# A change to a kernel

A Trainium2 kernel in Tile for eight cores. Each change is traced through the code before it is run; then its result is given, and at the end why.

## The inputs

From the reference program:

~~~python
D_MODEL = 2048
BATCH = 1
SEQ = 256
DEPTH = 1
POOL_WINDOWS = (2, 4, 8, 16)
POOL_GROUPS = 4
POOL_WIDTH = D_MODEL // 2
POOL_GROUP_DIM = POOL_WIDTH // POOL_GROUPS
GLA_HEADS = 4
GLA_KEY_DIM = D_MODEL // 2
GLA_VALUE_DIM = D_MODEL
GLA_HEAD_K = GLA_KEY_DIM // GLA_HEADS
GLA_HEAD_V = GLA_VALUE_DIM // GLA_HEADS
GLA_GATE_RANK = 16
GLA_GATE_TAU = 16.0
GLA_CHUNK = 64
D_FF = -(-8 * D_MODEL // (3 * 256)) * 256
N_BRANCHES = 2
EPS = 1e-6
IN_SIZES = (POOL_WIDTH, GLA_KEY_DIM, GLA_KEY_DIM, GLA_VALUE_DIM, GLA_GATE_RANK, GLA_VALUE_DIM, N_BRANCHES * D_MODEL)
D_IN = sum(IN_SIZES)
kernel_name = "hybrid_pool_gla_gated_block"
_drawn_inputs = setup_float32
def setup_float32(seed: int = 0) -> dict:
    key = jax.random.key(0)
    ks = jax.random.split(key, 20)
    f32 = jnp.float32
    L = DEPTH
    def nrm(k, shape, fan_in):
        return jax.random.normal(k, shape, f32) * (fan_in ** -0.5)
    def gain(k, shape):
        return 1.0 + 0.05 * jax.random.normal(k, shape, f32)
    return {
        "x": jax.random.normal(ks[0], (BATCH, SEQ, D_MODEL), f32),
        "norm_mix_pre": gain(ks[1], (L, D_MODEL)),
        "w_in": nrm(ks[2], (L, D_MODEL, D_IN), D_MODEL),
        "w_gate_up": nrm(ks[3], (L, GLA_GATE_RANK, GLA_KEY_DIM), GLA_GATE_RANK),
        "b_gate": 0.1 * jax.random.normal(ks[4], (L, GLA_KEY_DIM), f32),
        "w_pool": nrm(ks[5], (L, POOL_GROUPS, POOL_GROUP_DIM, POOL_GROUP_DIM), POOL_GROUP_DIM),
        "pool_scale": gain(ks[6], (L, POOL_WIDTH)),
        "gla_norm": gain(ks[7], (L, GLA_HEAD_V)),
        "w_branch_a": nrm(ks[8], (L, POOL_WIDTH, D_MODEL), POOL_WIDTH),
        "w_branch_b": nrm(ks[9], (L, GLA_VALUE_DIM, D_MODEL), GLA_VALUE_DIM),
        "b_branch_gates": 0.01 * jax.random.normal(ks[10], (L, N_BRANCHES, D_MODEL), f32),
        "w_out": nrm(ks[11], (L, D_MODEL, D_MODEL), D_MODEL),
        "norm_mix_post": gain(ks[12], (L, D_MODEL)),
        "norm_ffn_pre": gain(ks[13], (L, D_MODEL)),
        "w_ffn_gate": nrm(ks[14], (L, D_MODEL, D_FF), D_MODEL),
        "w_ffn_up": nrm(ks[15], (L, D_MODEL, D_FF), D_MODEL),
        "w_ffn_down": nrm(ks[16], (L, D_FF, D_MODEL), D_FF),
        "norm_ffn_post": gain(ks[17], (L, D_MODEL)),
    }
def setup_float32(seed=0):
    import zlib
    import numpy as np
    out = dict(_drawn_inputs(seed))
    spreads = {}
    factors = {'b_gate': 2.943, 'b_branch_gates': 8.0}
    for name, (base, spread) in spreads.items():
        noise = np.random.default_rng([zlib.crc32(name.encode()), seed]).standard_normal(out[name].shape)
        drawn = base * np.exp(spread * noise) if base else spread * noise
        out[name] = __import__('jax').numpy.asarray(drawn.astype(out[name].dtype))
    for name, factor in factors.items():
        out[name] = (out[name] * factor).astype(out[name].dtype)
    return out
def setup_inputs():
    return {k: jnp.asarray(v).astype(jnp.bfloat16) for k, v in setup_float32(0).items()}
~~~

## The kernel

This version passes the check below.

~~~python
import numpy as np
import concourse.bass as bass
from concourse import mybir
C8 = ("core_a", "core_b", "hbm")
F32 = mybir.dt.float32
BF = mybir.dt.bfloat16
I32 = mybir.dt.int32
U8 = mybir.dt.uint8
A = mybir.AluOpType
ACT = mybir.ActivationFunctionType
GROUPS = [list(range(8))]
EPS = 1e-6
D = 2048
P = 128
WINS = (2, 4, 8, 16)
SIZES = (64, 32, 16, 8, 4, 2, 1)
def input_shard_spec():
    return {
        "w_gate_up": (None, None, C8),
        "b_gate": (None, C8),
        "w_pool": (None, ("core_a", "core_b"), None, "hbm"),
        "pool_scale": (None, C8),
        "gla_norm": (None, "hbm"),
        "w_branch_a": (None, None, C8),
        "w_branch_b": (None, None, C8),
        "b_branch_gates": (None, None, C8),
        "w_out": (None, C8, None),
        "w_ffn_gate": (None, None, C8),
        "w_ffn_up": (None, None, C8),
        "w_ffn_down": (None, C8, None),
    }
def _consts():
    import ml_dtypes
    bf = ml_dtypes.bfloat16
    t = np.arange(P)
    cm = np.zeros((P, 9, P), np.float32)
    mk = np.zeros((P, 8, P), np.uint8)
    for l, s in enumerate(SIZES):
        for i in range(P):
            r = (i // (2 * s)) * 2 * s + s - 1
            if i > r:
                cm[r + 1 : i + 1, l, i] = 1
                mk[r - s + 1 : r + 1, l, i] = 1
            else:
                cm[i + 1 : r + 1, l, i] = 1
    cm[:, 7, :] = t[:, None] > t[None, :]
    cm[:, 8, :] = t[:, None] <= t[None, :]
    mk[:, 7, :] = np.eye(P)
    cm /= 16.0
    pool = np.zeros((8, P, 384), np.float32)
    for c in range(8):
        w = WINS[c // 2]
        full = np.zeros((256, 256), np.float32)
        for i in range(256):
            lo = max(i + 1 - w, 0)
            full[lo : i + 1, i] = 1.0 / (i + 1 - lo)
            full[i, i] -= 1.0
        pool[c, :, :256] = full[:128]
        pool[c, :, 256:] = full[128:, 128:]
    b8 = (t[:, None] // 8 == t[None, :] // 8).astype(np.float32)
    ident = np.eye(P, dtype=np.float32)
    return (
        cm.reshape(P, 9 * P).astype(bf),
        mk.reshape(P, 8 * P),
        pool.reshape(8 * P, 384).astype(bf),
        b8,
        ident,
        ident.astype(bf),
    )
def kernel(tc, ins, outs):
    nc = tc.nc
    cm_np, mk_np, pool_np, b8_np, idf_np, idb_np = _consts()
    cm_d = nc.inline_tensor(cm_np, "c_levels")
    mk_d = nc.inline_tensor(mk_np, "c_masks")
    pl_d = nc.inline_tensor(pool_np, "c_pool")
    b8_d = nc.inline_tensor(b8_np, "c_grp")
    idf_d = nc.inline_tensor(idf_np, "c_idf")
    idb_d = nc.inline_tensor(idb_np, "c_idb")
    x = ins["x"][0]
    w_in = ins["w_in"][0]
    out = outs[0][0]
    from contextlib import ExitStack
    with ExitStack() as st:
        sb = st.enter_context(tc.sbuf_pool(name="sb", bufs=1))
        ps = st.enter_context(tc.psum_pool(name="ps", bufs=8))
        st.enter_context(tc.manual_schedule(engines={mybir.EngineType.PE}))
        def bank(dt=F32):
            return ps.tile([P, 512 if dt == F32 else 1024], dt, tag="b", name="bank")
        cnt = [0]
        def sbt(shape, dt=BF, name=None, **kw):
            cnt[0] += 1
            size = int(np.prod(shape[1:])) * (4 if dt in (F32, I32) else 2)
            if name is None and size >= 256:
                kw = {"tag": f"r{size}", "bufs": 5}
            return sb.tile(shape, dt, name=name or f"t{cnt[0]}", **kw)
        def after(inst, *others, sync=True):
            kind = mybir.DependencyClass.Sync if sync else mybir.DependencyClass.NoSync
            for o in others:
                tc.add_manual_dep(
                    inst.ins, o.ins.name,
                    mybir.DependencyInfo(kind, mybir.DependencyReason.DATA), reason="order",
                )
        table = [None]
        since = []
        def use_table(name):
            i = nc.scalar.preload_act_table_set(name)
            after(i, *since, sync=False)
            since.clear()
            table[0] = i
        def act(*args, **kw):
            i = nc.scalar.activation(*args, **kw)
            after(i, table[0], sync=False)
            since.append(i)
            return i
        def rsqrt(dst, ssq, inv_n, n):
            t = sbt([P, n], F32)
            act(t[:], ssq, ACT.Ln, scale=inv_n, bias=epst[:])
            return act(dst, t[:], ACT.Exp, scale=-0.5)
        def newton(dst, ssq, inv_n, n):
            v = sbt([P, n], F32)
            y = sbt([P, n], F32)
            t = sbt([P, n], F32)
            nc.vector.tensor_scalar(v[:], ssq, inv_n, EPS, A.mult, A.add)
            nc.vector.tensor_scalar(
                t[:].bitcast(I32), v[:].bitcast(I32), 1, -1, A.logical_shift_right, A.bitwise_xor
            )
            nc.vector.tensor_tensor(y[:].bitcast(I32), t[:].bitcast(I32), magic[:, 0:n], A.add)
            for it in range(3):
                nc.vector.tensor_tensor(t[:], y[:], y[:], A.mult)
                nc.vector.tensor_tensor(t[:], t[:], v[:], A.mult)
                nc.vector.tensor_scalar(t[:], t[:], -0.5, 1.5, A.mult, A.add)
                nc.vector.tensor_tensor(dst if it == 2 else y[:], y[:], t[:], A.mult)
        def exchange(dst, src, pattern, mode, sizes=None, stream=None):
            with tc.collective(
                replica_groups=GROUPS, shared_outs=[dst], sems=1, stream=stream
            ) as cc:
                (recv,) = cc.sems
                inc = cc.remote_dma_broadcast_einops(
                    dst, src, remote_sem=recv, sizes=sizes, **{mode: pattern}
                )
                cc.wait_inc(recv, inc, acquire=[dst])
            return cc.last_trigger
        queue = []
        def ld(out_, in_, dep=None, depth=4):
            d = nc.sync.dma_start(out=out_, in_=in_, allow_slow_non_contiguous=True)
            if len(queue) >= depth:
                after(d, queue[-depth])
            if dep is not None:
                after(d, dep)
            queue.append(d)
            return d
        pid = nc.sync.partition_id()
        pidv = nc.vector.partition_id()
        gprow = sbt([16, P], BF, "gprow")
        nc.scalar.dma_start(out=gprow[:], in_=ins["norm_mix_pre"][0].rearrange("(a p) -> a p", p=P))
        idb = sbt([P, P], BF, "idb")
        nc.scalar.dma_start(out=idb[:], in_=idb_d[:, :])
        x_sb = [sbt([P, D], BF, f"x{h}", tag="xs", bufs=2) for h in range(2)]
        def load_x(h):
            for u, eng in ((0, nc.scalar), (1, nc.sync)):
                cs = slice(u * 1024, u * 1024 + 1024)
                eng.dma_start(out=x_sb[h][:, cs], in_=x[h * P : (h + 1) * P, cs])
        load_x(0)
        glr_own = sbt([P, 2, 16], BF, "glr_own")
        nc.sync.dma_start(
            out=glr_own[:],
            in_=w_in[bass.ds(pid * 256, 256), 5120:5136].rearrange("(a p) c -> p a c", p=P),
        )
        idf = sbt([P, P], F32, "idf")
        nc.scalar.dma_start(out=idf[:], in_=idf_d[:, :])
        wgu = sbt([33, P], BF, "wgu")
        nc.gpsimd.memset(wgu[:], 0.0)
        nc.scalar.dma_start(out=wgu[0:16, :], in_=ins["w_gate_up"][0])
        nc.scalar.dma_start(out=wgu[32:33, :], in_=ins["b_gate"][:, :])
        def wcol(base, n, tile_, step=4, dep=None):
            for a in range(0, 16, step):
                ld(
                    tile_[:, a : a + step, :],
                    w_in[a * P : (a + step) * P, bass.ds(base + pid * n, n)].rearrange(
                        "(a p) c -> p a c", p=P
                    ),
                    dep,
                )
        wq = sbt([P, 16, P], BF, "wq", tag="wq")
        wcol(1024, P, wq, 8)
        wk = sbt([P, 16, P], BF, "wk", tag="wk")
        wcol(2048, P, wk, 8)
        load_x(1)
        cm = sbt([P, 9, P], BF, "cm")
        ld(cm[:].rearrange("p a b -> p (a b)"), cm_d[:, :])
        wp = sbt([P, 16, P], BF, "wp")
        wcol(0, P, wp, 8)
        plm = sbt([P, 384], BF, "plm")
        ld(plm[:], pl_d[bass.ds(pid * P, P), :])
        mk = sbt([P, 8, P], U8, "mk")
        ld(mk[:].rearrange("p a b -> p (a b)"), mk_d[:, :])
        wv = sbt([P, 16, 256], BF, "wv", tag="wv")
        wcol(3072, 256, wv)
        gnorm = sbt([P, 2], BF, "gnorm")
        ld(gnorm[:], ins["gla_norm"][0].rearrange("(a p) -> p a", p=P))
        pscale = sbt([P, 1], BF, "pscale")
        ld(pscale[:], ins["pool_scale"][0].rearrange("(p o) -> p o", o=1))
        wpool = sbt([P, 2, P], BF, "wpool")
        ld(wpool[:], ins["w_pool"][0, 0].rearrange("(a p) c -> p a c", p=P))
        wr = sbt([P, 16, 256], BF, "wr", tag="wr")
        wcol(5136, 256, wr)
        bgate = sbt([P, 2, 256], BF, "bgate")
        ld(bgate[:], ins["b_branch_gates"][0:1].broadcast_to([P, 2, 256]))
        wg = [sbt([P, 16, 256], BF, f"wg{n}", tag=f"wg{n}") for n in range(2)]
        wcol(7184, 256, wg[0])
        wcol(9232, 256, wg[1])
        wa = sbt([P, 8, 256], BF, "wa", tag="wq")
        wb = sbt([P, 16, 256], BF, "wb")
        wo = sbt([P, 2, D], BF, "wo", tag="wr")
        x_own = sbt([P, 2, 256], BF, "x_own")
        b8 = sbt([P, P], F32, "b8")
        gains = {nm: sbt([P, 256], BF, nm) for nm in ("norm_mix_post", "norm_ffn_pre", "norm_ffn_post")}
        wgu_f = [
            [sbt([P, 16, 256 if jp < 2 else 192], BF, f"w{nm}{jp}") for nm in ("gate", "up")]
            for jp in range(3)
        ]
        wd2 = [sbt([P, 2, D], BF, f"wd{n}", tag=t) for n, t in enumerate(("wv", "wg0", "wg1"))]
        wd = [wd2[j // 2][:, j % 2] for j in range(6)]
        def load_wa(dep=None):
            src = ins["w_branch_a"][0].rearrange("(a p) c -> p a c", p=P)
            for a in range(0, 8, 4):
                ld(wa[:, a : a + 4], src[:, a : a + 4], dep)
        def load_wb(dep=None):
            src = ins["w_branch_b"][0].rearrange("(a p) c -> p a c", p=P)
            for a in range(0, 16, 4):
                ld(wb[:, a : a + 4], src[:, a : a + 4], dep)
        def load_wo(dep=None):
            src = ins["w_out"][0].rearrange("(a p) c -> p a c", p=P)
            for k in range(2):
                for c in range(2):
                    cs = slice(c * 1024, c * 1024 + 1024)
                    ld(wo[:, k, cs], src[:, k, cs], dep)
            ld(b8[:], b8_d[:, :])
            for h in range(2):
                ld(
                    x_own[:, h, :],
                    x[bass.ds(pid * 16 + h * P, 16), :].rearrange("p (f n) -> (p f) n", f=8),
                )
            for nm, g in gains.items():
                ld(g[:], ins[nm][0:1].rearrange("o (f n) -> o f n", f=8).broadcast_to([16, 8, 256]))
        wsrc = [ins[nm][0].rearrange("(a p) c -> p a c", p=P) for nm in ("w_ffn_gate", "w_ffn_up")]
        wd_v = ins["w_ffn_down"][0]
        def load_gu(jp, dep=None):
            lo, n = jp * 256, (256 if jp < 2 else 192)
            for i in range(2):
                for a in range(0, 16, 4):
                    ld(wgu_f[jp][i][:, a : a + 4, :], wsrc[i][:, a : a + 4, lo : lo + n], dep)
        def load_down(dep=None):
            for a in range(5):
                for c in range(2):
                    cs = slice(c * 1024, c * 1024 + 1024)
                    ld(wd[a][:, cs], wd_v[a * P : (a + 1) * P, cs], dep)
            ld(wd[5][0:64, :], wd_v[640:704, :], dep)
        load_wa()
        load_wb()
        epst = sbt([P, 1], F32, "epst")
        nc.vector.memset(epst[:], EPS)
        use_table("natural_log_exp_and_others")
        onesb = sbt([P, 1], BF, "onesb")
        nc.vector.memset(onesb[:], 1.0)
        magic = sbt([P, 8], I32, "magic")
        nc.vector.memset(magic[:], 0x5F3759DF + 1)
        wglr = sbt([P, 8, 2, 16], BF, "wglr")
        exchange(wglr[:], glr_own[:], "R p a c -> S p R a c", "repeat")
        gpf = sbt([P, 16], F32, "gpf")
        pt = bank(BF)
        nc.tensor.transpose(pt[:, 0:16], gprow[:], idb[0:16, 0:16])
        nc.vector.tensor_copy(gpf[:], pt[:, 0:16])
        gnf = sbt([P, 2], F32, "gnf")
        psf = sbt([P, 1], F32, "psf")
        H = range(2)
        hT = [sbt([P, 16, P], BF, f"hT{h}") for h in H]
        rx = [sbt([P, 1], F32, f"rx{h}") for h in H]
        Rb = [sbt([P, P], F32, f"Rb{h}") for h in H]
        V = [sbt([P, 256], BF, f"V{h}") for h in H]
        qT = [sbt([P, P], BF, f"qT{h}") for h in H]
        kT = [sbt([P, P], BF, f"kT{h}") for h in H]
        lsg = [sbt([P, P], BF, f"lsg{h}") for h in H]
        E = [sbt([P, 8, P], BF, f"E{h}") for h in H]
        Yk = [sbt([P, 8, P], BF, f"Yk{h}") for h in H]
        Yq = [sbt([P, 8, P], BF, f"Yq{h}") for h in H]
        pn = [sbt([P, P], BF, f"pn{h}") for h in H]
        pay1 = [sbt([P, 256 + 128 * h], BF, f"pay1{h}") for h in H]
        ev1 = [sbt([P, 8, 256 + 128 * h], BF, f"ev1{h}") for h in H]
        AT = [sbt([P, 128 + 128 * h], BF, f"AT{h}") for h in H]
        dT = [sbt([P, 2, P], BF, f"dT{h}") for h in H]
        sr = [sbt([P, 2, P], F32, f"sr{h}") for h in H]
        gt = [[sbt([P, 256], F32, f"gt{h}{n}") for n in range(2)] for h in H]
        pay2 = [sbt([P, 386], BF, f"pay2{h}") for h in H]
        ev2 = [sbt([P, 8, 386], BF, f"ev2{h}") for h in H]
        rh = [sbt([P, 4], F32, f"rh{h}") for h in H]
        ga = [sbt([P, 256], F32, f"ga{h}") for h in H]
        mb = [sbt([P, 256], BF, f"mb{h}") for h in H]
        mixp = [sbt([P, D], BF, f"mixp{h}", tag="mp", bufs=2) for h in H]
        ev3 = [sbt([P, 8, 256], BF, f"ev3{h}", tag="ev3", bufs=2) for h in H]
        x1 = [sbt([P, 256], F32, f"x1{h}") for h in H]
        h2 = [sbt([P, 256], BF, f"h2{h}") for h in H]
        pay4 = [sbt([P, 2, 8, 16], BF, f"pay4{h}") for h in H]
        ev4 = [sbt([P, 8, 2, 8, 16], BF, f"ev4{h}", tag="xs", bufs=2) for h in H]
        aT = [sbt([P, 6, P], BF, f"aT{h}") for h in H]
        fp = [sbt([P, D], BF, f"fp{h}", tag="mp", bufs=2) for h in H]
        ev5 = [sbt([P, 8, 256], BF, f"ev5{h}", tag="ev3", bufs=2) for h in H]
        ev6 = [sbt([P, 8, 256], BF, f"ev6{h}", tag="ev3", bufs=2) for h in H]
        def log_sigmoid(dst, src, n):
            za = sbt([P, n], F32)
            act(za[:], src, ACT.Abs)
            act(za[:], za[:], ACT.Exp, scale=-1.0)
            act(za[:], za[:], ACT.Ln, bias=1.0)
            nc.vector.scalar_tensor_tensor(dst, src, 0.0, za[:], A.min, A.subtract)
        def prep(h):
            junk = sbt([P, D], BF, f"junk{h}", tag="mp", bufs=2)
            ssx = sbt([P, 1], F32)
            act(junk[:], x_sb[h][:], ACT.Square, accum_out=ssx[:])
            for a in range(0, 16, 4):
                pt = bank(BF)
                for j in range(4):
                    nc.tensor.transpose(
                        pt[:, j * P : (j + 1) * P], x_sb[h][:, (a + j) * P : (a + j + 1) * P], idb[:]
                    )
                nc.vector.tensor_tensor(
                    hT[h][:, a : a + 4, :],
                    pt[:, 0:512].rearrange("p (a t) -> p a t", a=4),
                    gpf[:, a : a + 4].unsqueeze(2).broadcast_to([P, 4, P]),
                    A.mult,
                )
            rsqrt(rx[h][:], ssx[:], 1.0 / D, 1)
        def bcast_r(h):
            rxb = sbt([P, P], F32)
            nc.vector.tensor_copy(rxb[:], rx[h][:].broadcast_to([P, P]))
            b = bank()
            nc.tensor.matmul(b[:, 0:P], rxb[:], idf[:], start=True, stop=True)
            nc.vector.tensor_copy(Rb[h][:], b[:, 0:P])
        def natural(w, n, h):
            b = bank()
            for k in range(16):
                nc.tensor.matmul(b[:, 0:n], hT[h][:, k, :], w[:, k, :], start=(k == 0), stop=(k == 15))
            return b
        def tform(w, lo, h, b, off=0):
            for k in range(16):
                nc.tensor.matmul(
                    b[:, off : off + P], w[:, k, lo : lo + P], hT[h][:, k, :], start=(k == 0), stop=(k == 15)
                )
        def v_proj(h):
            b = natural(wv, 256, h)
            nc.scalar.activation(V[h][:], b[:, 0:256], ACT.Copy, scale=rx[h][:])
        def q_proj(h):
            b = bank()
            tform(wq, 0, h, b)
            nc.vector.scalar_tensor_tensor(qT[h][:], b[:, 0:P], 1.0 / 16.0, Rb[h][:], A.mult, A.mult)
        def k_proj(h):
            b = bank()
            tform(wk, 0, h, b)
            nc.vector.tensor_tensor(kT[h][:], b[:, 0:P], Rb[h][:], A.mult)
        glrT = [sbt([33, P], BF, f"glrT{h}") for h in H]
        for h in H:
            nc.gpsimd.memset(glrT[h][:], 0.0)
            nc.gpsimd.memset(glrT[h][32:33, :], 1.0)
            nc.gpsimd.memset(pay1[h][:, 0:P], 0.0)
        def glr_proj(h):
            b = bank()
            for k in range(16):
                nc.tensor.matmul(
                    b[0:16, 0:P], wglr[:, k // 2, k % 2, :], hT[h][:, k, :], start=(k == 0), stop=(k == 15)
                )
            nc.vector.tensor_tensor(glrT[h][0:16, :], b[0:16, 0:P], Rb[h][0:16, :], A.mult)
        def decay(h):
            b = bank()
            nc.tensor.matmul(b[:, 0:P], glrT[h][:], wgu[:], start=True, stop=True)
            log_sigmoid(lsg[h][:], b[:, 0:P], P)
        def levels(h):
            for g in range(2):
                gs = slice(g * 4, g * 4 + 4)
                b = bank()
                for j in range(4):
                    l = g * 4 + j
                    nc.tensor.matmul(
                        b[:, j * P : (j + 1) * P], lsg[h][:], cm[:, l + h if l == 7 else l, :],
                        start=True, stop=True,
                    )
                act(E[h][:, gs, :], b[:, :].rearrange("p (a t) -> p a t", a=4), ACT.Exp)
                for Y_, src in ((Yk, kT), (Yq, qT)):
                    nc.vector.tensor_tensor(
                        Y_[h][:, gs, :], E[h][:, gs, :],
                        src[h][:].unsqueeze(1).broadcast_to([P, 4, P]), A.mult,
                    )
        def scores(h):
            for l in (7, 0, 1, 2, 3, 4, 5, 6):
                if l in (7, 0, 4):
                    b = bank()
                    off = 0
                else:
                    off += P
                lh, rhs = (Yk[h][:, l, :], Yq[h][:, l, :]) if l < 7 else (kT[h][:], qT[h][:])
                nc.tensor.matmul(b[:, off : off + P], lh, rhs, start=True, stop=True)
                nc.vector.copy_predicated(pay1[h][:, 0:P], mk[:, l, :], b[:, off : off + P])
            if h:
                b = bank()
                nc.tensor.matmul(b[:, 0:P], Yk[0][:, 7, :], Yq[1][:, 7, :], start=True, stop=True)
                nc.scalar.copy(pay1[1][:, P : 2 * P], b[:, 0:P])
        def p_proj(h):
            b = natural(wp, P, h)
            nc.scalar.activation(pn[h][:], b[:, 0:P], ACT.Copy, scale=rx[h][:])
        def pool(h):
            b = bank()
            nc.tensor.matmul(b[:, 0:P], pn[0][:], plm[:, h * P : (h + 1) * P], start=True, stop=(h == 0))
            if h:
                nc.tensor.matmul(b[:, 0:P], pn[1][:], plm[:, 256:384], start=False, stop=True)
            nc.scalar.copy(pay1[h][:, 128 * (h + 1) : 128 * (h + 2)], b[:, 0:P])
        def pair_sum(h):
            w = 256 + 128 * h
            own = ev1[h][:].rearrange("p (g z) c -> p g (z c)", z=2)[:, bass.ds(pidv // 2, 1), :].rearrange(
                "p o c -> p (o c)"
            )
            nc.vector.tensor_tensor(AT[h][:], own[:, 0 : w - P], own[:, w : 2 * w - P], A.add)
            nc.vector.tensor_copy(dT[h][:], own.rearrange("p (z c) -> p z c", z=2)[:, :, w - P : w])
        def r_proj(h):
            b = bank()
            for vb in range(2):
                tform(wr, vb * P, h, b, vb * P)
            xr = sbt([P, 2, P], F32)
            nc.vector.tensor_tensor(
                xr[:], b[:, 0:256].rearrange("p (a t) -> p a t", a=2),
                Rb[h][:].unsqueeze(1).broadcast_to([P, 2, P]), A.mult,
            )
            log_sigmoid(sr[h][:].rearrange("p a t -> p (a t)"), xr[:].rearrange("p a t -> p (a t)"), 256)
            act(sr[h][:], sr[h][:], ACT.Exp)
            for vb in range(2):
                nc.vector.scalar_tensor_tensor(
                    sr[h][:, vb, :], sr[h][:, vb, :], gnf[:, vb : vb + 1], xr[:, vb, :], A.mult, A.mult
                )
        def gate_proj(h, n):
            b = natural(wg[n], 256, h)
            xg = sbt([P, 256], F32)
            nc.vector.scalar_tensor_tensor(xg[:], b[:, 0:256], rx[h][:], bgate[:, n, :], A.mult, A.add)
            log_sigmoid(gt[h][n][:], xg[:], 256)
            act(gt[h][n][:], gt[h][n][:], ACT.Exp)
        def o_proj(h):
            o2 = sbt([P, 2, P], BF, f"o2{h}")
            b = bank()
            for vb in range(2):
                vs = slice(vb * P, (vb + 1) * P)
                if h == 0:
                    nc.tensor.matmul(b[:, vs], V[0][:, vs], AT[0][:], start=True, stop=True)
                else:
                    nc.tensor.matmul(b[:, vs], V[0][:, vs], AT[1][:, P:256], start=True, stop=False)
                    nc.tensor.matmul(b[:, vs], V[1][:, vs], AT[1][:, 0:P], start=False, stop=True)
            nc.scalar.activation(o2[:], b[:, 0:256].rearrange("p (a t) -> p a t", a=2), ACT.Square)
            nc.vector.tensor_tensor(
                pay2[h][:, 0:256], b[:, 0:256], sr[h][:].rearrange("p a t -> p (a t)"), A.mult
            )
            b = bank()
            for kb in range(2):
                nc.tensor.matmul(b[:, 0:P], wpool[:, kb, :], dT[h][:, kb, :], start=(kb == 0), stop=(kb == 1))
            nc.scalar.activation(pay2[h][:, 256:384], b[:, 0:P], ACT.Copy, scale=psf[:])
            b = bank()
            for vb in range(2):
                nc.tensor.matmul(b[:, 0:1], o2[:, vb, :], onesb[:], start=(vb == 0), stop=(vb == 1))
            nc.vector.tensor_copy(pay2[h][:, 384:385], b[:, 0:1])
            nc.vector.tensor_tensor(pay2[h][:, 385:386], b[:, 0:1], pay2[h][:, 384:385], A.subtract)
            return exchange(ev2[h][:], pay2[h][:], "R p c -> S p R c", "repeat", stream=f"s{h}")
        def head_norm(h):
            ssq = sbt([P, 4], F32)
            sv = ev2[h][:, :, 384:386].rearrange("p (a z) o -> p a z o", z=2)
            nc.vector.tensor_reduce(ssq[:], sv, mybir.AxisListType.XY, A.add)
            rsqrt(rh[h][:], ssq[:], 1.0 / 512, 4)
        def branch_a(h):
            ba = bank()
            for R in range(8):
                nc.tensor.matmul(ba[:, 0:256], ev2[h][:, R, 256:384], wa[:, R, :], start=(R == 0), stop=(R == 7))
            nc.vector.tensor_tensor(ga[h][:], gt[h][0][:], ba[:, 0:256], A.mult)
        def branch_b(h):
            yb = sbt([P, 256], F32)
            for hd in range(4):
                bb = bank()
                for q in range(4):
                    R, vb = 2 * hd + q // 2, q % 2
                    nc.tensor.matmul(
                        bb[:, 0:256], ev2[h][:, R, vb * P : (vb + 1) * P], wb[:, 2 * R + vb, :],
                        start=(q == 0), stop=(q == 3),
                    )
                if hd == 0:
                    nc.vector.tensor_scalar(yb[:], bb[:, 0:256], rh[h][:, 0:1], None, A.mult)
                elif hd < 3:
                    nc.vector.scalar_tensor_tensor(
                        yb[:], bb[:, 0:256], rh[h][:, hd : hd + 1], yb[:], A.mult, A.add
                    )
                else:
                    nc.vector.tensor_tensor(yb[:], gt[h][1][:], yb[:], A.mult)
                    nc.vector.tensor_tensor(yb[:], yb[:], ga[h][:], A.add)
                    y3 = sbt([P, 256], F32)
                    nc.vector.scalar_tensor_tensor(
                        y3[:], bb[:, 0:256], rh[h][:, 3:4], gt[h][1][:], A.mult, A.mult
                    )
                    nc.vector.tensor_tensor(mb[h][:], yb[:], y3[:], A.add)
        def out_proj(h):
            pt = bank(BF)
            for j in range(2):
                nc.tensor.transpose(pt[:, j * P : (j + 1) * P], mb[h][:, j * P : (j + 1) * P], idb[:])
            mT = sbt([P, 256], BF)
            nc.vector.tensor_copy(mT[:], pt[:, 0:256])
            for c in range(4):
                b = bank()
                for kb in range(2):
                    nc.tensor.matmul(
                        b[:, :], mT[:, kb * P : (kb + 1) * P], wo[:, kb, c * 512 : (c + 1) * 512],
                        start=(kb == 0), stop=(kb == 1),
                    )
                if c % 2 == 0:
                    nc.scalar.copy(mixp[h][:, c * 512 : (c + 1) * 512], b[:, :])
                else:
                    nc.vector.tensor_copy(mixp[h][:, c * 512 : (c + 1) * 512], b[:, :])
            return exchange(
                ev3[h][:], mixp[h][:], "R (S p) (f n) -> S (p f) R n", "rearrange", {"f": 8}, f"s{h}"
            )
        def own_sum(ev):
            b = bank()
            for R in range(8):
                nc.tensor.matmul(b[:, 0:256], idb[:], ev[:, R, :], start=(R == 0), stop=(R == 7))
            return b
        def group_rsqrt(src, fn):
            sq = sbt([P, 256], F32)
            s = sbt([P, 1], F32)
            nc.scalar.activation(sq[:], src, ACT.Square, accum_out=s[:])
            g = bank()
            nc.tensor.matmul(g[:, 0:1], b8[:], s[:], start=True, stop=True)
            r = sbt([P, 1], F32)
            fn(r[:], g[:, 0:1], 1.0 / D, 1)
            return r
        def mix_norm(h):
            b = own_sum(ev3[h])
            r1 = group_rsqrt(b[:, 0:256], newton if h else rsqrt)
            t = sbt([P, 256], F32)
            nc.vector.scalar_tensor_tensor(t[:], b[:, 0:256], r1[:], gains["norm_mix_post"][:], A.mult, A.mult)
            nc.vector.tensor_tensor(x1[h][:], t[:], x_own[:, h, :], A.add)
        def ffn_norm(h):
            r2 = group_rsqrt(x1[h][:], newton if h else rsqrt)
            nc.vector.scalar_tensor_tensor(h2[h][:], x1[h][:], r2[:], gains["norm_ffn_pre"][:], A.mult, A.mult)
        def ffn_send(h):
            pt = bank(BF)
            for j in range(2):
                nc.tensor.transpose(pt[:, j * P : (j + 1) * P], h2[h][:, j * P : (j + 1) * P], idb[:])
            nc.vector.tensor_copy(
                pay4[h][:], pt[:, 0:256].rearrange("q (j p f) -> q j f p", j=2, f=8)
            )
            return exchange(ev4[h][:], pay4[h][:], "R q j f p -> S q R j f p", "repeat", stream=f"s{h}")
        wcomb = sbt([P, 16, P], BF, "wcomb", tag="wk")
        def combine():
            for a in range(0, 16, 4):
                for n in range(2):
                    nc.vector.tensor_copy(
                        wcomb[:, a : a + 4, n * 64 : n * 64 + 64], wgu_f[2][n][:, a : a + 4, 128:192]
                    )
        def gate_up(h, jp):
            b = bank()
            if jp < 2:
                blocks = [(j * 256 + n * P, wgu_f[jp][n], j * P) for j in range(2) for n in range(2)]
            else:
                blocks = [(0, wgu_f[2][0], 0), (P, wgu_f[2][1], 0), (256, wcomb, 0)]
            for off, w, lo in blocks:
                for k in range(16):
                    nc.tensor.matmul(
                        b[:, off : off + P], w[:, k, lo : lo + P],
                        ev4[h][:, :, k % 2, k // 2, :], start=(k == 0), stop=(k == 15),
                    )
            nb = 2 if jp < 2 else 1
            v = b[:, 0 : nb * 256].rearrange("p (j n t) -> p j n t", j=nb, n=2)
            sg = sbt([P, 2, P], F32)
            act(sg[:, 0:nb, :], v[:, :, 0, :], ACT.Silu)
            nc.vector.tensor_tensor(aT[h][:, 2 * jp : 2 * jp + nb, :], sg[:, 0:nb, :], v[:, :, 1, :], A.mult)
            if jp == 2:
                act(sg[0:64, 1, :], b[0:64, 256:384], ACT.Silu)
                nc.vector.tensor_tensor(aT[h][0:64, 5, :], sg[0:64, 1, :], b[64:128, 256:384], A.mult)
        def down(h, cs=range(4)):
            for c in cs:
                b = bank()
                for j in range(6):
                    mw = P if j < 5 else 64
                    nc.tensor.matmul(
                        b[:, :], aT[h][0:mw, j, :], wd[j][0:mw, c * 512 : (c + 1) * 512],
                        start=(j == 0), stop=(j == 5),
                    )
                if c % 2 == 0:
                    nc.scalar.copy(fp[h][:, c * 512 : (c + 1) * 512], b[:, :])
                else:
                    nc.vector.tensor_copy(fp[h][:, c * 512 : (c + 1) * 512], b[:, :])
        def send5(h):
            exchange(
                ev5[h][:], fp[h][:], "R (S p) (f n) -> S (p f) R n", "rearrange", {"f": 8}, f"s{h}"
            )
        def final(h):
            b = own_sum(ev5[h])
            r = group_rsqrt(b[:, 0:256], rsqrt if h else newton)
            t = sbt([P, 256], F32)
            nc.vector.scalar_tensor_tensor(t[:], b[:, 0:256], r[:], gains["norm_ffn_post"][:], A.mult, A.mult)
            y = sbt([P, 256], BF)
            nc.vector.tensor_tensor(y[:], t[:], x1[h][:], A.add)
            exchange(ev6[h][:], y[:], "R q n -> S q R n", "repeat", stream=f"s{h}")
            nc.sync.dma_start(
                out=out[h * P : (h + 1) * P, :].rearrange("(R p) (f n) -> (p f) R n", p=16, f=8),
                in_=ev6[h][:],
            )
        def send1(h):
            return exchange(ev1[h][:], pay1[h][:], "R p c -> S p R c", "repeat", stream=f"s{h}")
        prep(0)
        bcast_r(0)
        q_proj(0)
        glr_proj(0)
        k_proj(0)
        decay(0)
        prep(1)
        bcast_r(1)
        levels(0)
        q_proj(1)
        glr_proj(1)
        scores(0)
        k_proj(1)
        decay(1)
        p_proj(0)
        pool(0)
        send1(0)
        p_proj(1)
        pool(1)
        levels(1)
        v_proj(0)
        scores(1)
        trig = send1(1)
        load_wo(trig)
        nc.vector.tensor_copy(gnf[:], gnorm[:])
        nc.vector.tensor_copy(psf[:], pscale[:])
        v_proj(1)
        pair_sum(0)
        r_proj(0)
        r_proj(1)
        o_proj(0)
        gate_proj(0, 0)
        pair_sum(1)
        o_proj(1)
        load_gu(0)
        gate_proj(0, 1)
        head_norm(0)
        branch_a(0)
        branch_b(0)
        gate_proj(1, 0)
        trig = out_proj(0)
        load_gu(1)
        gate_proj(1, 1)
        head_norm(1)
        branch_a(1)
        branch_b(1)
        mix_norm(0)
        out_proj(1)
        ffn_norm(0)
        trig = ffn_send(0)
        load_gu(2, trig)
        load_down()
        use_table("silu_and_others")
        gate_up(0, 0)
        mix_norm(1)
        gate_up(0, 1)
        ffn_norm(1)
        combine()
        gate_up(0, 2)
        ffn_send(1)
        gate_up(1, 0)
        gate_up(1, 1)
        gate_up(1, 2)
        use_table("natural_log_exp_and_others")
        down(0)
        send5(0)
        down(1, (0, 1))
        final(0)
        down(1, (2, 3))
        send5(1)
        final(1)
~~~

## The check

Each version is built for the chip and then run in the instruction-level simulator with its race detector on. The run must end, and the outputs must be finite and agree with the reference within bounds. A version can fail by a data race, a semaphore race, a deadlock, NaN or inf, wrong values, a read of memory that it has not written, or a refusal by the build. The simulator fills memory that was never written with NaN and refuses most reads of bytes that still belong to an earlier tile. Tile gives a tile its slot at its first write; tiles of one tag take their slots in the order in which the code first writes them, while other ready work may be reordered; a deadlock over slots is found when the kernel is built.

## Change 1, to the kernel above

~~~diff
--- before.py
+++ after.py
@@ -34,7 +34,7 @@
     bf = ml_dtypes.bfloat16
     t = np.arange(P)
     cm = np.zeros((P, 9, P), np.float32)
-    mk = np.zeros((P, 8, P), np.uint8)
+    mk = np.zeros((P, 8, P), np.float32)
     for l, s in enumerate(SIZES):
         for i in range(P):
             r = (i // (2 * s)) * 2 * s + s - 1
@@ -61,7 +61,7 @@
     ident = np.eye(P, dtype=np.float32)
     return (
         cm.reshape(P, 9 * P).astype(bf),
-        mk.reshape(P, 8 * P),
+        mk.reshape(P, 8 * P).astype(bf),
         pool.reshape(8 * P, 384).astype(bf),
         b8,
         ident,
@@ -91,7 +91,7 @@
             cnt[0] += 1
             size = int(np.prod(shape[1:])) * (4 if dt in (F32, I32) else 2)
             if name is None and size >= 256:
-                kw = {"tag": f"r{size}", "bufs": 5}
+                kw = {"tag": f"r{size}", "bufs": 4}
             return sb.tile(shape, dt, name=name or f"t{cnt[0]}", **kw)
         def after(inst, *others, sync=True):
             kind = mybir.DependencyClass.Sync if sync else mybir.DependencyClass.NoSync
@@ -166,6 +166,7 @@
             out=glr_own[:],
             in_=w_in[bass.ds(pid * 256, 256), 5120:5136].rearrange("(a p) c -> p a c", p=P),
         )
+        load_x(1)
         idf = sbt([P, P], F32, "idf")
         nc.scalar.dma_start(out=idf[:], in_=idf_d[:, :])
         wgu = sbt([33, P], BF, "wgu")
@@ -183,27 +184,30 @@
                 )
         wq = sbt([P, 16, P], BF, "wq", tag="wq")
         wcol(1024, P, wq, 8)
+        cm = sbt([P, 9, P], BF, "cm")
+        ld(cm[:].rearrange("p a b -> p (a b)"), cm_d[:, :])
         wk = sbt([P, 16, P], BF, "wk", tag="wk")
         wcol(2048, P, wk, 8)
-        load_x(1)
-        cm = sbt([P, 9, P], BF, "cm")
-        ld(cm[:].rearrange("p a b -> p (a b)"), cm_d[:, :])
+        mk = sbt([P, 8, P], BF, "mk")
+        ld(mk[:].rearrange("p a b -> p (a b)"), mk_d[:, :])
         wp = sbt([P, 16, P], BF, "wp")
         wcol(0, P, wp, 8)
         plm = sbt([P, 384], BF, "plm")
         ld(plm[:], pl_d[bass.ds(pid * P, P), :])
-        mk = sbt([P, 8, P], U8, "mk")
-        ld(mk[:].rearrange("p a b -> p (a b)"), mk_d[:, :])
         wv = sbt([P, 16, 256], BF, "wv", tag="wv")
         wcol(3072, 256, wv)
+        wr = sbt([P, 16, 256], BF, "wr", tag="wr")
+        wcol(5136, 256, wr)
         gnorm = sbt([P, 2], BF, "gnorm")
-        ld(gnorm[:], ins["gla_norm"][0].rearrange("(a p) -> p a", p=P))
+        nc.scalar.dma_start(
+            out=gnorm[:], in_=ins["gla_norm"][0].rearrange("(a p) -> p a", p=P), allow_slow_non_contiguous=True
+        )
         pscale = sbt([P, 1], BF, "pscale")
-        ld(pscale[:], ins["pool_scale"][0].rearrange("(p o) -> p o", o=1))
+        nc.scalar.dma_start(
+            out=pscale[:], in_=ins["pool_scale"][0].rearrange("(p o) -> p o", o=1), allow_slow_non_contiguous=True
+        )
         wpool = sbt([P, 2, P], BF, "wpool")
         ld(wpool[:], ins["w_pool"][0, 0].rearrange("(a p) c -> p a c", p=P))
-        wr = sbt([P, 16, 256], BF, "wr", tag="wr")
-        wcol(5136, 256, wr)
         bgate = sbt([P, 2, 256], BF, "bgate")
         ld(bgate[:], ins["b_branch_gates"][0:1].broadcast_to([P, 2, 256]))
         wg = [sbt([P, 16, 256], BF, f"wg{n}", tag=f"wg{n}") for n in range(2)]
@@ -211,15 +215,15 @@
         wcol(9232, 256, wg[1])
         wa = sbt([P, 8, 256], BF, "wa", tag="wq")
         wb = sbt([P, 16, 256], BF, "wb")
-        wo = sbt([P, 2, D], BF, "wo", tag="wr")
+        wo = sbt([P, 2, D], BF, "wo", tag="wv")
         x_own = sbt([P, 2, 256], BF, "x_own")
         b8 = sbt([P, P], F32, "b8")
         gains = {nm: sbt([P, 256], BF, nm) for nm in ("norm_mix_post", "norm_ffn_pre", "norm_ffn_post")}
         wgu_f = [
-            [sbt([P, 16, 256 if jp < 2 else 192], BF, f"w{nm}{jp}") for nm in ("gate", "up")]
-            for jp in range(3)
+            [sbt([P, 16, 256 if jp < 1 else 448], BF, f"w{nm}{jp}") for nm in ("gate", "up")]
+            for jp in range(2)
         ]
-        wd2 = [sbt([P, 2, D], BF, f"wd{n}", tag=t) for n, t in enumerate(("wv", "wg0", "wg1"))]
+        wd2 = [sbt([P, 2, D], BF, f"wd{n}", tag=t) for n, t in enumerate(("wr", "wg0", "wg1"))]
         wd = [wd2[j // 2][:, j % 2] for j in range(6)]
         def load_wa(dep=None):
             src = ins["w_branch_a"][0].rearrange("(a p) c -> p a c", p=P)
@@ -246,10 +250,10 @@
         wsrc = [ins[nm][0].rearrange("(a p) c -> p a c", p=P) for nm in ("w_ffn_gate", "w_ffn_up")]
         wd_v = ins["w_ffn_down"][0]
         def load_gu(jp, dep=None):
-            lo, n = jp * 256, (256 if jp < 2 else 192)
+            lo, n, st_ = (0, 256, 4) if jp < 1 else (256, 448, 2)
             for i in range(2):
-                for a in range(0, 16, 4):
-                    ld(wgu_f[jp][i][:, a : a + 4, :], wsrc[i][:, a : a + 4, lo : lo + n], dep)
+                for a in range(0, 16, st_):
+                    ld(wgu_f[jp][i][:, a : a + st_, :], wsrc[i][:, a : a + st_, lo : lo + n], dep)
         def load_down(dep=None):
             for a in range(5):
                 for c in range(2):
@@ -258,6 +262,7 @@
             ld(wd[5][0:64, :], wd_v[640:704, :], dep)
         load_wa()
         load_wb()
+        load_wo()
         epst = sbt([P, 1], F32, "epst")
         nc.vector.memset(epst[:], EPS)
         use_table("natural_log_exp_and_others")
@@ -281,7 +286,7 @@
         qT = [sbt([P, P], BF, f"qT{h}") for h in H]
         kT = [sbt([P, P], BF, f"kT{h}") for h in H]
         lsg = [sbt([P, P], BF, f"lsg{h}") for h in H]
-        E = [sbt([P, 8, P], BF, f"E{h}") for h in H]
+        E = [sbt([P, 8, P], BF, f"E{h}", tag=f"E{h}") for h in H]
         Yk = [sbt([P, 8, P], BF, f"Yk{h}") for h in H]
         Yq = [sbt([P, 8, P], BF, f"Yq{h}") for h in H]
         pn = [sbt([P, P], BF, f"pn{h}") for h in H]
@@ -360,15 +365,15 @@
         for h in H:
             nc.gpsimd.memset(glrT[h][:], 0.0)
             nc.gpsimd.memset(glrT[h][32:33, :], 1.0)
-            nc.gpsimd.memset(pay1[h][:, 0:P], 0.0)
         def glr_proj(h):
             b = bank()
             for k in range(16):
                 nc.tensor.matmul(
                     b[0:16, 0:P], wglr[:, k // 2, k % 2, :], hT[h][:, k, :], start=(k == 0), stop=(k == 15)
                 )
+            return b
+        def decay(h, b):
             nc.vector.tensor_tensor(glrT[h][0:16, :], b[0:16, 0:P], Rb[h][0:16, :], A.mult)
-        def decay(h):
             b = bank()
             nc.tensor.matmul(b[:, 0:P], glrT[h][:], wgu[:], start=True, stop=True)
             log_sigmoid(lsg[h][:], b[:, 0:P], P)
@@ -389,19 +394,25 @@
                         src[h][:].unsqueeze(1).broadcast_to([P, 4, P]), A.mult,
                     )
         def scores(h):
-            for l in (7, 0, 1, 2, 3, 4, 5, 6):
-                if l in (7, 0, 4):
-                    b = bank()
-                    off = 0
-                else:
-                    off += P
-                lh, rhs = (Yk[h][:, l, :], Yq[h][:, l, :]) if l < 7 else (kT[h][:], qT[h][:])
-                nc.tensor.matmul(b[:, off : off + P], lh, rhs, start=True, stop=True)
-                nc.vector.copy_predicated(pay1[h][:, 0:P], mk[:, l, :], b[:, off : off + P])
+            pm = sbt([P, 8, P], BF, f"pm{h}", tag=f"E{h}")
+            for g in range(2):
+                b = bank()
+                for j in range(4):
+                    l = 4 * g + j
+                    lh, rhs = (Yk[h][:, l, :], Yq[h][:, l, :]) if l < 7 else (kT[h][:], qT[h][:])
+                    nc.tensor.matmul(b[:, j * P : (j + 1) * P], lh, rhs, start=True, stop=True)
+                nc.vector.tensor_tensor(
+                    pm[:, 4 * g : 4 * g + 4, :], b[:, :].rearrange("p (a t) -> p a t", a=4),
+                    mk[:, 4 * g : 4 * g + 4, :], A.mult,
+                )
+            return pm
+        def score_sum(h, pm):
+            b = bank()
+            for l in range(8):
+                nc.tensor.matmul(b[:, 0:P], idb[:], pm[:, l, :], start=(l == 0), stop=(l == 7))
             if h:
-                b = bank()
-                nc.tensor.matmul(b[:, 0:P], Yk[0][:, 7, :], Yq[1][:, 7, :], start=True, stop=True)
-                nc.scalar.copy(pay1[1][:, P : 2 * P], b[:, 0:P])
+                nc.tensor.matmul(b[:, P : 2 * P], Yk[0][:, 7, :], Yq[1][:, 7, :], start=True, stop=True)
+            nc.scalar.copy(pay1[h][:, 0 : P + h * P], b[:, 0 : P + h * P])
         def p_proj(h):
             b = natural(wp, P, h)
             nc.scalar.activation(pn[h][:], b[:, 0:P], ACT.Copy, scale=rx[h][:])
@@ -553,14 +564,14 @@
             for a in range(0, 16, 4):
                 for n in range(2):
                     nc.vector.tensor_copy(
-                        wcomb[:, a : a + 4, n * 64 : n * 64 + 64], wgu_f[2][n][:, a : a + 4, 128:192]
+                        wcomb[:, a : a + 4, n * 64 : n * 64 + 64], wgu_f[1][n][:, a : a + 4, 384:448]
                     )
         def gate_up(h, jp):
             b = bank()
             if jp < 2:
                 blocks = [(j * 256 + n * P, wgu_f[jp][n], j * P) for j in range(2) for n in range(2)]
             else:
-                blocks = [(0, wgu_f[2][0], 0), (P, wgu_f[2][1], 0), (256, wcomb, 0)]
+                blocks = [(0, wgu_f[1][0], 256), (P, wgu_f[1][1], 256), (256, wcomb, 0)]
             for off, w, lo in blocks:
                 for k in range(16):
                     nc.tensor.matmul(
@@ -607,56 +618,56 @@
         def send1(h):
             return exchange(ev1[h][:], pay1[h][:], "R p c -> S p R c", "repeat", stream=f"s{h}")
         prep(0)
+        prep(1)
+        g0 = glr_proj(0)
+        g1 = glr_proj(1)
         bcast_r(0)
+        bcast_r(1)
+        decay(0, g0)
+        decay(1, g1)
         q_proj(0)
-        glr_proj(0)
+        q_proj(1)
+        levels(0)
         k_proj(0)
-        decay(0)
-        prep(1)
-        bcast_r(1)
-        levels(0)
-        q_proj(1)
-        glr_proj(1)
-        scores(0)
+        levels(1)
         k_proj(1)
-        decay(1)
+        p0 = scores(0)
         p_proj(0)
+        p1 = scores(1)
+        p_proj(1)
+        score_sum(0, p0)
         pool(0)
         send1(0)
-        p_proj(1)
+        score_sum(1, p1)
         pool(1)
-        levels(1)
+        send1(1)
         v_proj(0)
-        scores(1)
-        trig = send1(1)
-        load_wo(trig)
+        v_proj(1)
         nc.vector.tensor_copy(gnf[:], gnorm[:])
         nc.vector.tensor_copy(psf[:], pscale[:])
-        v_proj(1)
+        r_proj(0)
         pair_sum(0)
-        r_proj(0)
         r_proj(1)
         o_proj(0)
+        pair_sum(1)
         gate_proj(0, 0)
-        pair_sum(1)
         o_proj(1)
         load_gu(0)
         gate_proj(0, 1)
+        gate_proj(1, 0)
+        gate_proj(1, 1)
         head_norm(0)
         branch_a(0)
         branch_b(0)
-        gate_proj(1, 0)
-        trig = out_proj(0)
-        load_gu(1)
-        gate_proj(1, 1)
         head_norm(1)
         branch_a(1)
+        out_proj(0)
         branch_b(1)
+        out_proj(1)
+        load_gu(1)
         mix_norm(0)
-        out_proj(1)
         ffn_norm(0)
         trig = ffn_send(0)
-        load_gu(2, trig)
         load_down()
         use_table("silu_and_others")
         gate_up(0, 0)
~~~

### Trace

1. The hunks, in order.
 - `_consts`: `mk` becomes a float array, returned as bf16.
 - `sbt`: the rotating tags `r{size}` go from 5 slots to 4.
 - Loads: `load_x(1)` moves earlier; `cm` moves before `wk`; `mk` becomes a BF tile loaded after `wk`; `wr` moves before `wpool`; `gnorm` and `pscale` move to the scalar queue.
 - Tags: `wo` takes tag "wv", `wd0` takes "wr"; `wgu_f` becomes two pairs of widths 256 and 448.
 - `load_gu`: step 2 for the wide pair. `load_wo()` moves up after `load_wb()`.
 - `E[h]` gets an explicit tag, shared by the new `pm`.
 - The `pay1` memset goes; `glr_proj` returns its bank and `decay(h, b)` reads it.
 - `scores` becomes masked products into `pm`; `score_sum` adds them on the PE.
 - `combine` and `gate_up` index the wide pair.
 - The call sequence at the end is reordered.

2. The mask. `mk_d` is bf16 with 1024 columns, and the tile is [P, 8, P] BF, so the DMA has one dtype on both sides. The product takes `b[:, :]` (PSUM, F32, 4 by 128) and `mk[:, 4*g : 4*g+4, :]` (SBUF), writing `pm` in SBUF. The Trainium skill's PSUM page allows a VectorE instruction one tensor input from PSUM, and this has one. The masks of the eight levels select disjoint entries, with the identity at l = 7, so a sum replaces the predicated copies. Legal.

3. `score_sum`. For h = 0 the eight matmuls fill columns 0..127, started at l = 0, and the copy takes 0..127. For h = 1 a ninth matmul with `start=True` writes columns 128..255 of the same bank. Does clearing the bits for the whole bank harm the first group? That group has already closed at l = 7, and only bits are cleared, so its data stays. The copy writes `pay1[1][:, 0:256]`. `pool` writes 128..255 for h = 0 and 256..383 for h = 1. All of `pay1` is covered without the memset.

4. Weight tiles. Before: 4 × 16 × 256 × 2 = 32768 B of pairs plus 2 × 16 × 192 × 2 = 12288 B, in all 45056. After: 2 × 8192 + 2 × 14336 = 45056 B. Columns 256..703 land in pair 1. `gate_up(h, 1)` reads 0..255 of it, `jp == 2` reads 256..383, and `combine` reads 384..447. These match the old 0..127 and 128..191 of the third pair. The fewer rotating slots outweigh the mask's extra 1024 B, and `pm` reuses an existing slot.

5. Early `load_wo()`. `wo` waits for the slot of `wv`, whose last readers are in `v_proj(1)`. Could the sync queue then hold back something that `v_proj(1)` needs? Its inputs are `wv`, `hT[1]` and `rx[1]`; `wv` and `x_sb` are queued before `wo`. On the PE, earlier work needs `wq`, `wk`, `wp`, `cm`, `mk`, `plm`, all queued earlier, and `wglr`, whose source load is near the front. `wa` already waits for `wq` in the same way, ahead of `wo`. No cycle is visible in the printed lines.

6. Banks. `prep(0)` and `prep(1)` take four each; `g0` and `g1` take the ninth and tenth, after VectorE has read the first two. `bcast_r` and `decay` need further banks, freed by the other `hT` writes. `g0` is read at the start of `decay(0, g0)`, before that call's own bank. In `decay`, `glrT[h][0:16, :]` uses `Rb[h]`, written by `bcast_r(h)` before it. This chain closes.

7. Now the writers and readers in the new call order. The calls run `q_proj(0)`, `q_proj(1)`, `levels(0)`, `k_proj(0)`, `levels(1)`, `k_proj(1)`. The body of `levels` lies outside the changed lines, and its end, shown as context, is as before:
 `for Y_, src in ((Yk, kT), (Yq, qT)):`
 with `src[h][:].unsqueeze(1).broadcast_to([P, 4, P])` as an operand of `nc.vector.tensor_tensor`.
 So `levels(0)` at g = 0 issues `Yk[0][:, 0:4, :] = E[0][:, 0:4, :] * kT[0]`, then the same for `Yq` with `qT[0]`. At g = 1 it does levels 4..7.

8. Who writes `kT[0]` before that read? The only write in the file is in `k_proj`: `nc.vector.tensor_tensor(kT[h][:], b[:, 0:P], Rb[h][:], A.mult)`. `k_proj(0)` is called after `levels(0)`. Does some other line fill the tile? `kT = [sbt([P, P], BF, f"kT{h}") for h in H]` only declares it; no memset or DMA names it. It has its own name and so its own tag: no earlier tile supplies bytes either.

9. Could reordering place `k_proj(0)`'s write first? The dependency tracker takes accesses in traced order: the read of `kT[0]` in `levels(0)` precedes the write, which makes the pair write-after-read. The write is thus held behind the read. PE order is manual as well: the key matmuls come after the level matmuls of `levels(0)`. No schedule makes the read see the key projection.

10. Trip h = 1 is the same: `levels(1)` reads `kT[1]` before `k_proj(1)`. `qT` is safe in both trips, since both `q_proj` calls precede. The moved `k_proj` calls do precede `scores`, which reads `kT[h]` at l = 7; that read is covered.

11. Forecast. `levels(0)` reads `kT[0]`, a tile with no write, and therefore no slot, at that point in the code; this holds on every schedule. It should be met as a read of unwritten memory, at build or at the read itself. NaN in `Yk` would be only the consequence. The mask, bank and tag changes close and raise nothing earlier.

Verdict before the run: it reads memory that it has not written, or goes out of bounds (chance of passing: 3 in 100).

### Result

The version read memory that it had not written, or went out of bounds.

~~~text
concourse.bass_interp.WorkerFailure: Worker process crashed during simulation: 1 (exit code 1), 2 (exit code 1), 3 (exit code 1), 4 (exit code 1), 5 (exit code 1), 6 (exit code 1), 7 (exit code 1), 8 (exit code 1)
Worker 1 raised RuntimeError: Attempt to read data for sbuf tensor kT0_227 (id: 59) accessed memory that's uninitialized
(The other workers' errors are in this exception's `raised`, and on stderr.)
~~~

## Trying a fix

Steps 7 to 10 found this fault. The message's `kT0_227` is `kT[0]`, which `levels(0)` reads before `k_proj(0)`, its only writer; all workers, 1 to 8, crashed. `levels(1)` repeats the slip with `kT[1]`. Each key projection must precede its own `levels` call, so both pairs of calls are exchanged.

~~~diff
--- before.py
+++ after.py
@@ -628,8 +628,8 @@
         q_proj(0)
         q_proj(1)
+        k_proj(0)
         levels(0)
-        k_proj(0)
+        k_proj(1)
         levels(1)
-        k_proj(1)
         p0 = scores(0)
         p_proj(0)
~~~

Both `kT` tiles are now written before `Yk` or `scores` reads them, and `bcast_r` has already supplied `Rb`. The patch adds no tile, bank or byte; each `k_proj` takes one bank that VectorE frees without needing later PE work. The masked sum, the shared `E` and `pm` slots and the early `wo` load have not yet been proved by a full run. Their orders close in the code, so a hidden second fault is a modest risk. Chance of passing: 88 in 100.

The patched version passed the check.

The run confirms that calling each `k_proj(h)` before `levels(h)` cures the fault, and the patched version was not run on a chip. The patch gives up the change's placing of the key matmuls behind the level matmuls on the PE. Another place to mend is the product loop in `levels`, moved out and called after `k_proj(h)`. The other hunks passed only together; none was tested alone.

## Why change 1 failed

The rule comes from the code and the message: a later write cannot supply an earlier read in traced order, and the check refuses a VectorE read, as here, of bytes that no earlier write has filled. The starting kernel was protected by calling each `k_proj(h)` before `levels(h)`.

A chip would be harmed (not run): by the code, `Yk` would hold products of bytes not yet written by the projection, nothing rewrites `Yk`, and `scores` uses it for levels 0 to 6.

The trace in hindsight. The forecast was right. Steps 7 and 8 decided it: the new order of calls, then the search for a writer of `kT[0]`. Steps 9 and 10 shut out a rescue by reordering and covered h = 1.

Step 6 is false in "`g0` and `g1` take the ninth and tenth". One `bank(BF)` is taken earlier for the `gpf` transpose, so the two `prep` calls take the second to ninth, and `g0` and `g1` take the tenth and eleventh. Its conclusion does not change.

Step 11 left "at build or at the read itself" open; the result settles it as the read in simulation. The patched version leaves the mask, bank, tag and early-load changes of steps 2 to 6 as they were, and passes.

To carry over. When a change reorders calls to helper functions, list every tile that each helper's body reads without having written it first, including those in its unchanged lines, and check that a write of the bytes read comes earlier for each half.
